# A change to a kernel

A Trainium2 kernel in Tile. Each change is traced through the code before it is run; then its result is given, and at the end why.

## The inputs

From the reference program:

~~~python
D_MODEL = 1024
BATCH = 1
SEQ = 512
DEPTH = 2
CHUNK = 64
N_A = max(1, DEPTH // 2)
N_B = DEPTH - N_A
GDN_HEADS = 8
GDN_HEAD_DIM = 128
GDN_WIDTH = GDN_HEADS * GDN_HEAD_DIM
CONV_WIDTH = 4
SB_HEADS = 16
SB_HEAD_DIM = 64
SB_WIDTH = SB_HEADS * SB_HEAD_DIM
Q_BLOCK = 128
EPS = 1e-6
DEPTH_2 = 1
ATT_HEADS = 16
ATT_KV_HEADS = 2
ATT_HEAD_DIM = 64
WINDOW = 128
ROPE_DIM = ATT_HEAD_DIM // 4
ROPE_THETA = 500000.0
ML_HEADS = 8
ML_QK_DIM = 64
ML_V_DIM = 128
ML_CHUNK = 64
GATE_CAP = 15.0
PEER_HEADS = 8
PEER_KEY_DIM = 128
N_KEYS = 128
N_EXPERTS = N_KEYS * N_KEYS
PEER_TOPK = 16
PEER_TOKEN_BLOCK = 128
ATT_Q_W = ATT_HEADS * ATT_HEAD_DIM
ATT_KV_W = ATT_KV_HEADS * ATT_HEAD_DIM
ML_QK_W = ML_HEADS * ML_QK_DIM
ML_V_W = ML_HEADS * ML_V_DIM
IN_SPLITS = (ATT_Q_W, ATT_KV_W, ATT_KV_W, ML_QK_W, ML_QK_W, ML_V_W, ML_HEADS, ML_HEADS, ML_V_W, D_MODEL, D_MODEL)
IN_WIDTH = ATT_Q_W + 2 * ATT_KV_W + 2 * ML_QK_W + 2 * ML_V_W + 2 * ML_HEADS + 2 * D_MODEL
def setup_inputs(seed=0):
    out = dict(first_inputs(seed))
    for name, value in second_inputs(seed + 1).items():
        if name != "x":
            out[name + "_2"] = value
    return out
def setup_inputs(seed=0):
    import zlib
    import numpy as np
    out = dict(_drawn_inputs(seed))
    spreads = {}
    factors = {'norm_g': 3.134,
     'o_gain_a': 4.105,
     'kv_norm_g': 5.047,
     'b_ada_kv': 3.674,
     'k_gain': 8.0,
     'q_gain_b': 8.0,
     'ml_i_bias_2': 64.0,
     'q_norm_gain_2': 37.782,
     'k_norm_gain_2': 33.661,
     'attn_sinks_2': 64.0,
     'ml_out_norm_gain_2': 30.4,
     'norm1_gain_2': 2.878,
     'norm2_gain_2': 8.0}
    for name, (base, spread) in spreads.items():
        noise = np.random.default_rng([zlib.crc32(name.encode()), seed]).standard_normal(out[name].shape)
        drawn = base * np.exp(spread * noise) if base else spread * noise
        out[name] = __import__('jax').numpy.asarray(drawn.astype(out[name].dtype))
    for name, factor in factors.items():
        out[name] = (out[name] * factor).astype(out[name].dtype)
    return out
~~~

## The kernel

This version passes the check below. Parts that the changes do not touch are left out, as marked.

~~~python
import math
from contextlib import ExitStack
import numpy as np
import concourse.bass as bass
import concourse.tile as tile
from concourse import mybir
from concourse._compat import with_exitstack
F32 = mybir.dt.float32
F32R = mybir.dt.float32r
I32 = mybir.dt.int32
U32 = mybir.dt.uint32
BF16 = mybir.dt.bfloat16
# ... lines 13 to 15 left out
P = 128
T = 512
D = 1024
KC = D // P
NT = T // P
EPS = 1e-6
NEG = -float(2.0 ** 100)
CONST = {n: i for i, n in enumerate((
    "id", "one", "bd", "nui", "sbm", "dcm", "str", "lv0", "lv1", "lv2", "lv3", "lv4", "lv5", "lv0t",
    "wp", "wc", "sel"))}
class Net:
    def __init__(self, ctx, tc, a, dump=None):
# ... lines 28 to 31 left out
        self.ps = ctx.enter_context(tc.tile_pool(name="ps", bufs=2, space=bass.MemoryType.PSUM))
# ... lines 33 to 40 left out
    def ring(self, blocks, raw, split, part=KC):
# ... lines 42 to 45 left out
        self.ws = self.wstack.enter_context(self.tc.tile_pool(name=f"ws{self.uid}", bufs=split, side="right"))
    def pj(self):
        if self.spare:
            tag = self.spare.pop(0)
            if tag != "pj":
                return self.pg(tag)
        self.uid += 1
        return self.ps.tile([P, 512], F32, tag="pj", name=f"pj{self.uid}")
    def psum(self, stack, **bufs):
        self.uid += 1
        self.pp = stack.enter_context(self.tc.tile_pool(name=f"pp{self.uid}", bufs=1, space=bass.MemoryType.PSUM))
        self.pbufs = bufs
        self.tag = next(iter(bufs))
    def pg(self, tag=None):
        self.uid += 1
        tag = tag or self.tag
        return self.pp.tile([P, 512], F32, tag=tag, name=f"{tag}{self.uid}", bufs=self.pbufs[tag])
# ... lines 63 to 74 left out
    def split(self, h, l, src, ea=None, eb=None):
        nc = self.nc
        if ea is None:
            nc.scalar.activation(h, src, AF.Copy)
        else:
            ea.tensor_copy(h, src)
        return (eb or nc.vector).tensor_tensor(l, src, h.bitcast(F32), op=ALU.subtract)
    def mm3(self, out, lh, ll, rh, rl, start, stop):
        mm = self.nc.tensor.matmul
        mm(out, lh, rh, start=start, stop=False)
        mm(out, lh, rl, start=False, stop=False)
        mm(out, ll, rh, start=False, stop=stop)
    def colsum(self, out, sq, n, first=True, last=True):
        for i in range(NT):
            self.nc.tensor.matmul(out[:, i:i + 1], sq[:, i * P:(i + 1) * P], self.ones[:, :1], start=first and i == 0,
                                  stop=last, skip_group_check=True)
    def rsqrt(self, pool, src, shape, scale, name, bufs=None):
        nc = self.nc
        n = math.prod(shape)
        v = pool.tile([P, n], F32, tag=f"rv{n}", name=f"rv_{name}", **({} if bufs is None else {"bufs": bufs}))
# ... lines 95 to 97 left out
    def rows_of(self, cols, psum=None):
        p = self.pg(psum)
# ... lines 100 to 102 left out
    def setup(self):
        nc, a, const = self.nc, self.a, self.const
        self.cols = const.tile([P, a["cols"].shape[1]], F32, name="cols")
# ... lines 106 to 127 left out
    def ada(self, pool, w, j, bias, out, off=False):
# ... lines 129 to 134 left out
        def two():
# ... lines 136 to 138 left out
        return two
    def rstd(self, pool, xT, name, psum=None):
# ... lines 141 to 148 left out
        return self.rows_of(v, psum)
# ... lines 150 to 162 left out
    def modnorm_block(self, pool, xT, r, scale, shift, H, L, name, k, tag="n", bufs=None):
        nc = self.nc
        n = pool.tile([P, T], F32, tag=tag, name=f"n_{name}{k}", **({} if bufs is None else {"bufs": bufs}))
# ... lines 166 to 170 left out
        self.split(H[:, k], L[:, k], n, eb=nc.gpsimd if k % 2 else nc.vector)
    def wtile(self, w, j0, n=2, ks=slice(0, KC)):
# ... lines 173 to 175 left out
        for j in range(n):
            raw = self.wr.tile([P, KC, P], F32, tag="raw", name=f"wr{self.uid}_{j}")
# ... lines 178 to 180 left out
        def at(k):
            f = k // self.part
            if f not in parts:
                fs = slice(max(f * self.part, ks.start), min((f + 1) * self.part, ks.stop))
                wh = self.ws.tile([P, self.blocks, self.part, P], F32R, tag="wh", name=f"wh{self.uid}")
                wl = self.ws.tile([P, self.blocks, self.part, P], F32R, tag="wl", name=f"wl{self.uid}")
                o = slice(fs.start - f * self.part, fs.stop - f * self.part)
                for j, raw in enumerate(raws):
                    self.split(wh[:, j, o], wl[:, j, o], raw[:, fs], eb=nc.gpsimd if self.uid % 9 else nc.vector)
# ... lines 190 to 193 left out
    def proj_T(self, w, j0, nblk, act, cb, ks=slice(0, KC)):
# ... lines 195 to 207 left out
    def proj_tok(self, w, j0, nblk, act, cb):
        H, L = act
        for g in range(0, nblk, 2):
            n = min(2, nblk - g)
            at = self.wtile(w, j0 + g, n)
            for i2 in range(0, NT, 2):
                p = self.pj()[:, :2 * n * P].rearrange("p (i c) -> p i c", i=2)
                for i in range(2):
                    tt = slice((i2 + i) * P, (i2 + i + 1) * P)
                    for k in range(KC):
                        self.mm3(p[:, i].rearrange("p (j c) -> p j c", j=n), H[:, k, tt], L[:, k, tt], *at(k), k == 0, k == KC - 1)
                cb(g, n, i2, p)
    def proj_small(self, w16, act, cb):
        H, L = act
        p = self.pg()
        for i in range(NT):
            for k in range(KC):
                self.mm3(p[:, i * 16:(i + 1) * 16], H[:, k, i * P:(i + 1) * P], L[:, k, i * P:(i + 1) * P],
                         w16[0][:, k], w16[1][:, k], k == 0, k == KC - 1)
        cb(p[:, :NT * 16].rearrange("p (i c) -> p i c", i=NT))
    def residual(self, w, act, gate, x_in, x_out, scratch=None, parts=(slice(0, KC),)):
        nc = self.nc
        held = {}
        def cb(j, p, first, last):
            src = x_in(j) if first else held.pop(j)
            out = x_out[:, j] if last else src
            if gate is None:
                nc.vector.tensor_tensor(out, src, p, op=ALU.add)
            else:
                nc.vector.scalar_tensor_tensor(out, p, gate[:, j:j + 1], src, op0=ALU.mult, op1=ALU.add)
            held[j] = out
            if last:
                held["sq"] = self.square(out, src if scratch is None else scratch(j), held.get("sq"), nc.vector)
        for ks in parts:
            self.proj_T(w, 0, KC, act, lambda j, p: cb(j, p, ks is parts[0], ks is parts[-1]), ks=ks)
        self.uid += 1
        self.rms = self.mean([held["sq"]], f"x{self.uid}")
COLS = {}
def _layout_cols(widths):
    o = 0
    for name, w in widths:
        COLS[name] = (o, w)
        o += w
    return o
_layout_cols([("norm_g", 16), ("b_ada", 48), ("kv_norm_g", 8), ("b_ada_kv", 16),
              ("conv_w", 96), ("o_gain", 1), ("k_gain", 1), ("q_gain", 1),
              ("norm1", 8), ("qn", 64), ("kn", 64), ("ml_gain", 8), ("norm2", 8),
              ("alog", 1), ("dtb", 1), ("mib", 1), ("mfb", 1), ("sink", 16), ("invf", 8)])
class Gdn(Net):
# ... lines 257 to 267 stand in the diff
        self.mods = self.const.tile([P, 64], F32, name="mods")
        m = lambda o, n=8: self.mods[:, o:o + n]
        self.mod0, self.mod1, self.modk = m(0, 24), m(24, 24), m(48, 16)
        with ExitStack() as st:
            self.ring(1, self.RAW, self.SB_, self.PART)
            self.psum(st, n=2, v0=1, v1=1, s0=1, s1=1)
            hp = st.enter_context(tc.tile_pool(name="g_h", bufs=1))
            rw = st.enter_context(tc.tile_pool(name="g_rows", bufs=1))
            ap = st.enter_context(tc.tile_pool(name="g_ada", bufs=2))
            ac = st.enter_context(tc.tile_pool(name="g_adac", bufs=1))
            hH = hp.tile([P, KC, T], F32R, tag="hH", name="hH")
            hL = hp.tile([P, KC, T], F32R, tag="hL", name="hL")
            act = (hH, hL)
            w = a["w_in_a"]
            rts = ExitStack()
            rt = rts.enter_context(tc.tile_pool(name="g_rt", bufs=1))
            with tc.tile_pool(name="g_t", bufs=2) as tmp, tc.tile_pool(name="g_ada0", bufs=self.A0) as ap0:
                xT = self.xtile("x0")
                self.ada_setup(ac, ap)
                for k in range(KC):
                    (nc.sync if k % 2 else nc.scalar).dma_start(xT[:, k], a["xT"][k * P:(k + 1) * P, :])
                first = {cb: (p, tmp.tile([P, KC, P], F32, name=f"w0_{cb}", bufs=1)) for cb, p in zip(
                    self.FIRST, (self.pj(), self.pj(), self.pg("s0"), self.pg("v0"), self.pg("v1")))}
                w16 = [tmp.tile([P, KC, 40], dt, name=f"w16{n}", bufs=1) for n, dt in (("", F32), ("h", F32R), ("l", F32R))]
                r = self.rstd(tmp, xT, "l0", psum="n")
                pba = self.pg("s1")
                sc = rw.tile([P, KC], F32, name="sc0")
                parts = {}
                for k in range(KC):
                    if k % 2 == 0:
                        for cb, (p, raw) in first.items():
                            nc.sync.dma_start(raw[:, k:k + 2], w[cb][:, k:k + 2])
                        if k == 0:
                            nc.sync.dma_start(w16[0], a["w16_a"])
                            self.split(w16[1], w16[2], w16[0])
                    for j in (8 + k, k):
                        self.ada(ap0, a["w_ada"][0], j, self.col("b_ada", j, 1), self.mod0[:, j:j + 1], j in self.OFF)()
                    nc.vector.scalar_tensor_tensor(sc[:, k:k + 1], self.mod0[:, 8 + k:9 + k], 1.0, self.col("norm_g", k, 1),
                                                   op0=ALU.add, op1=ALU.mult)
                    self.modnorm_block(tmp, xT, r, sc, self.mod0[:, :8], hH, hL, "l0", k)
                    for cb, (p, raw) in first.items():
                        if k % 2 == 0:
                            parts[cb] = [tmp.tile([P, 2, P], F32R, tag=f"w0{s}", name=f"w0{s}{cb}_{k}", bufs=self.WB) for s in "hl"]
                            self.split(*parts[cb], raw[:, k:k + 2], eb=nc.gpsimd)
# ... lines 312 to 314 left out
                first = {cb: p for cb, (p, _) in first.items()}
            self.spare = self.SPARE_0.split()
# ... lines 317 to 323 left out
            nc.scalar.activation(nea, self.col("alog")[:8], AF.Exp)
            nc.scalar.activation(t1, pa, AF.Abs, bias=dtb)
            nc.scalar.activation(t1, t1, AF.Exp, scale=-1.0)
# ... lines 327 to 333 left out
            nc.scalar.activation(t2, G, AF.Exp)
# ... lines 335 to 337 left out
            nc.scalar.activation(kd, kd, AF.Exp)
# ... lines 339 to 341 left out
            pc = self.pg("n")
# ... lines 343 to 349 left out
            self.split(rr[0:8], rr[32:40], G)
            self.split(rr[64:72], rr[96:104], beta)
            rts.close()
            self.hs = st.enter_context(tc.tile_pool(name="g_hs", bufs=1))
            hd = st.enter_context(tc.tile_pool(name="g_hd", bufs=1))
# ... lines 355 to 379 left out
            came = [self.ada(ap, *late.pop(0)) for _ in range(2)]
# ... lines 381 to 392 left out
            def project(h):
                for cb in range(h, 32, 8):
                    done = (lambda j, p: conv(cb, p)) if cb < 24 else lambda j, p: silu_z(h, p)
                    if cb in first:
                        done(0, first[cb])
# ... lines 398 to 412 left out
            for k in range(KC):
                self.split(oH[:, k], oL[:, k], oT[:, k])
# ... lines 415 to 420 left out
            class Out:
                def __getitem__(_, at):
# ... lines 423 to 429 left out
    def rep(self, j, rr):
        p = self.pg()
        self.nc.tensor.matmul(p, self.selr[:, j:j + 1].to_broadcast([P, P]), rr, start=True, stop=True)
        return p
    def gdn_head(self, hd, h, q, k, v, z, gcol, rows, oT):
        nc = self.nc
        dcm, strm, lvs, lv0t = self.masks
        mm = nc.tensor.matmul
        self.tag = "n"
        new = lambda tag, shape, bufs=1: hd.tile([P] + shape, F32, tag=tag, name=f"{tag}{h}", bufs=bufs)
        late = lambda tag, shape, bufs=1: self.hs.tile([P] + shape, F32, tag=tag, name=f"{tag}{h}", bufs=bufs)
# ... lines 441 to 443 left out
        ss = new("kss", [NT], 2)
        sq = new("sq", [T], 2)
        pk = self.pg()
        for i in range(NT):
            nc.tensor.transpose(pk[:, i * P:(i + 1) * P], k[:, i * P:(i + 1) * P], self.ident)
        for i in range(NT):
            tt = slice(i * P, (i + 1) * P)
# ... lines 451 to 455 left out
        kw, kd, vb = new("kw", [NT, P], 2), late("kd", [NT, P], 2), new("vb", [NT, P], 2)
# ... lines 457 to 459 left out
        kb = new("kb", [T])
        nc.vector.tensor_tensor(kb, k, self.rows_of(bk), op=ALU.mult)
        sq = new("sq", [T], 2)
        nc.scalar.activation(sq, q, AF.Square)
        p = self.pg()
# ... lines 465 to 468 left out
        eg = new("eg", [T])
        nc.scalar.activation(eg, pG, AF.Exp)
        A, B = late("A", [NT, P], 3), new("B", [NT, P], 2)
# ... lines 472 to 474 left out
        nc.scalar.activation(A, A, AF.Exp)
        nc.gpsimd.tensor_tensor(B, A, strm.unsqueeze(1).to_broadcast([P, NT, P]), op=ALU.mult)
        for i2 in range(0, NT, 2):
            p = self.pg().rearrange("p (i a c) -> p i a c", i=2, a=2)
            for i in range(2):
                tt = slice((i2 + i) * P, (i2 + i + 1) * P)
                for j, x in enumerate((kb, q)):
                    mm(p[:, i, j], k[:, tt], x[:, tt], start=True, stop=True)
# ... lines 483 to 490 left out
        p = self.pg()
# ... lines 492 to 495 left out
        p = self.pg()
        for i in range(NT):
            nc.tensor.transpose(p[:, i * P:(i + 1) * P], B[:, i], self.ident)
        Ls = new("Ls", [NT, P], 2)
# ... lines 500 to 502 left out
        X, XT = new(f"X{v}", [NT, P], 2), new(f"XT{v}", [NT, P])
# ... lines 504 to 507 left out
        for lv in range(1, 6):
            Lm = new(f"Lm{v}", [NT, P])
            nc.gpsimd.tensor_tensor(Lm, Ls, bc(lvs[lv]), op=ALU.mult)
            if lv > 1:
                pW = self.pg()
                for i in range(NT):
                    nc.tensor.transpose(pW[:, i * P:(i + 1) * P], X[:, i], self.ident)
                XT = new(f"XT{v}", [NT, P])
                nc.scalar.copy(XT, v4(pW))
            pY = self.pg()
            for i in range(NT):
                mm(pY[:, i * P:(i + 1) * P], Lm[:, i], X[:, i], start=True, stop=True)
            Y = new(f"Y{v}", [NT, P])
            nc.scalar.copy(Y, v4(pY))
            pZ = self.pg()
            for i in range(NT):
                mm(pZ[:, i * P:(i + 1) * P], XT[:, i], Y[:, i], start=True, stop=True)
            X2 = new(f"X{v}", [NT, P], 2)
# ... lines 526 to 528 left out
        p = self.pg()
        for i in range(NT):
            mm(p[:, i * P:(i + 1) * P], X[:, i], vb[:, i], start=True, stop=True)
        nc.scalar.copy(u, v4(p))
        p = self.pg()
        for i in range(NT):
            mm(p[:, i * P:(i + 1) * P], kw[:, i], X[:, i], start=True, stop=True)
# ... lines 536 to 539 left out
        ps = self.pg(f"s{h % 2}")
        S = None
        for c in range(T // 64):
            i, b = divmod(c, 2)
            pr, qr = slice(b * 64, b * 64 + 64), slice(64 - b * 64, 128 - b * 64)
            R, pS = ps[:, b * 256:b * 256 + P], ps[:, b * 256 + P:b * 256 + 256]
            if S is not None:
                mm(R, WQ[:, i, b].rearrange("p a c -> p (a c)"), S, start=True, stop=True, skip_group_check=True)
                nc.vector.tensor_tensor(u[pr, i], u[pr, i], R[pr], op=ALU.subtract)
                nc.scalar.copy(o[pr, i], R[qr])
            if c < T // 64 - 1:
                mm(pS, kd[pr, i], u[pr, i], start=True, stop=True, skip_group_check=True)
                S2 = late(f"S{h % 2}", [P], 2)
                if S is None:
                    nc.vector.tensor_copy(S2, pS)
                else:
                    nc.vector.scalar_tensor_tensor(S2, S, gl[:, c:c + 1], pS, op0=ALU.mult, op1=ALU.add)
                S = S2
        for i in range(NT):
            mm(ps[:, i * P:(i + 1) * P], A[:, i], u[:, i], start=True, stop=True, skip_group_check=True)
# ... lines 560 to 563 left out
        for _ in range(2):
            nc.vector.tensor_tensor(ss, ss, rq, op=ALU.mult)
        r = self.rsqrt(self.hs, ss, [NT], 1.0 / 128, f"o{h}", bufs=2)
        nc.vector.tensor_tensor(r, r, rq, op=ALU.mult)
        nc.gpsimd.tensor_tensor(o, o, r.unsqueeze(2).to_broadcast([P, NT, P]), op=ALU.mult)
        for i in range(NT):
            nc.tensor.transpose(ps[:, i * P:(i + 1) * P], o[:, i], self.ident)
        self.aside(nc.vector.scalar_tensor_tensor(oT[:, h], ps, self.ogh, z, op0=ALU.mult, op1=ALU.mult))
DH_SCALE = float(128 ** -0.5)
class Sb(Gdn):
    def headnorm(self, pool, name, gain, out, after=None, swap=None):
        nc = self.nc
        xs = {}
        def cb(g, n, i2, p):
            w = 2 * n
            x = pool.tile([P, T], F32, tag="nsq", name=f"nsq_{name}{g}_{i2}", bufs=3)[:, :w * 128]
            x = x.rearrange("p (i a b) -> p i a b", i=2, b=64)
            pv = p.rearrange("p i (a b) -> p i a b", b=64)
            nc.scalar.activation(x, pv, AF.Square)
            ss = pool.tile([P, 2, w], F32, tag=f"nss{w}", name=f"nss_{name}{g}_{i2}")
            nc.vector.tensor_reduce(ss, x, axis=AX.X, op=ALU.add)
            r = self.rsqrt(pool, ss.rearrange("p i a -> p (i a)"), [2 * w], 1.0 / 64, f"{name}{g}_{i2}")
            r = r.rearrange("p (i a) -> p i a", i=2).unsqueeze(3).to_broadcast([P, 2, w, 64])
            nc.vector.tensor_tensor(x, pv, r, op=ALU.mult)
            if after is not None:
                after(x, i2)
            xs[i2] = x
            if i2 < NT - 2:
                return
            for j in range(n):
                for which in (0, 1)[:1 if swap is None else 2]:
                    pT = self.pg(self.TT)
                    for t2 in range(0, NT, 2):
                        src = xs[t2][:, :, 2 * j:2 * j + 2]
                        if which:
                            sw = pool.tile([P, 2, 2, 64], F32, tag="nsw", name=f"nsw_{name}{g}_{t2}")
                            for e in range(2):
                                nc.gpsimd.tensor_copy(sw[:, :, e], src[:, :, 1 - e])
                            src = sw
                        for i in range(2):
                            t0 = (t2 + i) * P
                            nc.tensor.transpose(pT[:, t0:t0 + P], src[:, i].rearrange("p a b -> p (a b)"), self.ident)
                    nc.scalar.activation(swap if which else out(g + j), pT, AF.Copy, scale=gain)
        return cb
    def sb(self, x1):
# ... lines 609 to 616 stand in the diff
            big = lambda tag, name: hp.tile([P, KC, T], F32R, tag=tag, name=name)
            kH, kL, hH, hL = big("kH", "kH"), big("kL", "kL"), big("hH1", "hH1"), big("hL1", "hL1")
            idr, sbm, nui = self.load_const(kv, ("id", "sbm", "nui"), F32R)
            nones = kv.tile([P, P], F32R, name="nones")
            nc.vector.tensor_scalar(nones, self.ones, -1.0, None, op0=ALU.mult)
            r = self.rstd(wk, x1, "l1")
            tc.keep_in_program_order(nc.scalar.preload_act_table_set("natural_log_exp_and_others"))
            sk, sc = kv.tile([P, KC], F32, name="sck"), kv.tile([P, KC], F32, name="sc1")
            nc.vector.scalar_tensor_tensor(sk, self.modk[:, 8:16], 1.0, self.col("kv_norm_g"), op0=ALU.add, op1=ALU.mult)
            nc.vector.scalar_tensor_tensor(sc, self.mod1[:, 8:16], 1.0, self.col("norm_g", 8, 8), op0=ALU.add, op1=ALU.mult)
            qg = kv.tile([P, 1], F32, name="qg8")
            nc.vector.tensor_scalar(qg, self.col("q_gain"), 0.125, None, op0=ALU.mult)
            self.spare = self.SPARE_SB.split()
            self.modnorm(wk, x1, r, sk, self.modk[:, :8], kH, kL, "lk", "q1", 4)
            self.modnorm(wk, x1, r, sc, self.mod1[:, :8], hH, hL, "l1", "q1", 4)
            kT = kv.tile([P, KC, T], F32, name="kT")
            v = kv.tile([P, NT, D], F32, name="v")
            self.proj_tok(a["w_kv"], 0, 8, (kH, kL), self.headnorm(wk, "k", self.col("k_gain"), lambda j: kT[:, j]))
            self.proj_tok(a["w_kv"], 8, 8, (kH, kL),
                          lambda g, n, i, p: nc.scalar.copy(v[:, i:i + 2, g * P:(g + n) * P], p))
            oH, oL = big("kH", "oH1"), big("kL", "oL1")
            z = {}
            def silu_z(j, p):
                t = z[j] = wk.tile([P, T], F32, tag="z1", name=f"z1_{j}", bufs=3)
                nc.vector.tensor_scalar(t, p, -80.0, None, op0=ALU.max)
                nc.scalar.activation(t, t, AF.Exp, scale=-1.0)
                nc.scalar.activation(t, t, AF.Ln, bias=1.0)
                nc.scalar.activation(t, t, AF.Exp, scale=-1.0)
                nc.vector.tensor_tensor(t, t, p, op=ALU.mult)
            q = {}
            def query(j):
                q[j] = wk.tile([P, T], F32, tag="q1", name=f"q1_{j}", bufs=4)
                return q[j]
            for j2 in range(0, 8, 2):
# ... lines 651 to 703 stand in the diff
    GA, GM = (0, 0, 0, 8), (0, 0, 0, 8)
    def rope_tables(self, pool):
        nc = self.nc
        n = NT * 8
        pi = pool.tile([P, NT], I32, name="pos_i")
        nc.sync.dma_start(pi, self.a["pos"])
        pf = pool.tile([P, NT], F32, name="pos_f")
        nc.vector.tensor_copy(pf, pi)
        ang = pool.tile([P, NT, 8], F32, name="ang")
        nc.vector.tensor_tensor(ang, pf.unsqueeze(2).to_broadcast([P, NT, 8]),
                                self.col("invf").unsqueeze(1).to_broadcast([P, NT, 8]), op=ALU.mult)
        out = []
        for quarter in (0.25, 0.0):
            k = pool.tile([P, NT, 8], F32, name=f"turns{int(quarter * 4)}")
            r = pool.tile([P, NT, 8], F32, name=f"rope{int(quarter * 4)}")
            nc.vector.tensor_scalar(k, ang, 1.0 / (2 * math.pi), quarter, op0=ALU.mult, op1=ALU.add)
            nc.vector.tensor_scalar(k, k, ROUND, None, op0=ALU.add)
            nc.vector.tensor_scalar(k, k, ROUND, None, op0=ALU.subtract)
            if quarter:
                nc.vector.tensor_scalar(k, k, quarter, None, op0=ALU.subtract)
            src = ang
            for c in (TWO_PI_1, TWO_PI_2, TWO_PI_3):
                nc.vector.scalar_tensor_tensor(r, k, -c, src, op0=ALU.mult, op1=ALU.add)
                src = r
            nc.vector.tensor_scalar(r, r, 3.1415925, -3.1415925, op0=ALU.min, op1=ALU.max)
            nc.scalar.activation(r, r, AF.Sin)
            out.append(r)
        return out
    def rope(self, pool, cos, sin, gain, w):
        nc = self.nc
        def after(x, i2):
            g = gain.unsqueeze(1).unsqueeze(1).to_broadcast([P, 2, w, 64])
            nc.gpsimd.tensor_tensor(x, x, g, op=ALU.mult)
            c = cos[:, i2:i2 + 2].unsqueeze(2).to_broadcast([P, 2, w, 8])
            s = sin[:, i2:i2 + 2].unsqueeze(2).to_broadcast([P, 2, w, 8])
            t = pool.tile([P, 4, 2, w, 8], F32, tag=f"rope{w}", name="rope_t")
            x1, x2 = x[:, :, :, 0:8], x[:, :, :, 8:16]
            for k, (u, v) in enumerate(((x1, c), (x2, s), (x2, c), (x1, s))):
                nc.vector.tensor_tensor(t[:, k], u, v, op=ALU.mult)
            nc.vector.tensor_tensor(x1, t[:, 0], t[:, 1], op=ALU.subtract)
            nc.vector.tensor_tensor(x2, t[:, 2], t[:, 3], op=ALU.add)
        return after
    def window_pair(self, wk, j, qT, kTx, v, wmask, idr, aH, aL):
        nc = self.nc
        mm = nc.tensor.matmul
        kv = j // 4
        po = self.pg("x")
        sink = self.col("sink", 2 * j, 2).unsqueeze(1).to_broadcast([P, 2, 2])
        for t2 in range(0, NT, 2):
            small = lambda n: wk.tile([P, 2, 2], F32, tag=n, name=f"{n}{j}_{t2}", bufs=3)
            mx, den, sm = small("mx"), small("den"), small("sm")
            lg = []
            for e in range(2):
                L = self.pg("l").rearrange("p (i s) -> p i s", i=2)
                lg.append(L)
                pr = slice(e * 64, e * 64 + 64)
                for i in range(2):
                    tb = t2 + i
                    n = P if tb == 0 else 2 * P
                    mm(L[:, i], idr, wmask[tb > 0], start=True, stop=False)
                    mm(L[:, i, 2 * P - n:], qT[pr, tb * P:(tb + 1) * P], kTx[e == kv][pr, (tb + 1) * P - n:(tb + 1) * P],
# ... lines 765 to 769 left out
            nc.scalar.activation(den, den, AF.Exp)
            Pm = [wk.tile([P, 2, 2 * P], F32, tag="Pm", name=f"Pm{j}_{t2}_{e}", bufs=4) for e in range(2)]
            for e in range(2):
                for i in range(2):
                    nc.scalar.activation(Pm[e][:, i], lg[e][:, i], AF.Exp, bias=mx[:, i, e:e + 1], accum_out=sm[:, i, e:e + 1])
            nc.vector.tensor_tensor(den, den, sm, op=ALU.add)
            nc.vector.reciprocal(den, den)
            for e in range(2):
                pr = slice(e * 64, e * 64 + 64)
                pT = self.pg("pt")
# ... lines 780 to 787 left out
                PT = wk.tile([P, 4, P], F32, tag="PT", name=f"PT{j}_{e}_{t2}")
# ... lines 789 to 791 left out
                for i in range(2):
                    tb = t2 + i
                    n = min(tb + 1, 2)
                    for b in range(n):
                        mm(po[pr, tb * P:(tb + 1) * P], v[:, tb + 1 - n + b, kv * 64:kv * 64 + 64], PT[:, k],
                           start=b == 0, stop=b == n - 1)
                        k += 1
        self.split(aH[:, j], aL[:, j], po)
    def gate_rows(self, rows, rw, tmp, act):
# ... lines 801 to 803 left out
        self.split(w16[1], w16[2], w16[0])
        p = self.pg()
# ... lines 806 to 810 left out
        row = lambda n, w=T: rest.pop() if w == T else rt.tile([8, w], F32, name=f"m_{n}")
# ... lines 812 to 818 left out
        nc.scalar.activation(t, f, AF.Abs)
        nc.scalar.activation(t, t, AF.Exp, scale=-1.0)
# ... lines 821 to 843 left out
        nc.scalar.activation(wi, wi, AF.Exp)
        nc.vector.tensor_tensor(ch(ws), ch(av), bc(ml), op=ALU.subtract)
        nc.scalar.activation(ws, ws, AF.Exp)
        nc.vector.tensor_tensor(b, b, M, op=ALU.add)
        nc.scalar.activation(b, b, AF.Exp, scale=-2.0)
        nc.vector.tensor_scalar(M, M, -1.0, None, op0=ALU.mult)
        pc = self.pg()
# ... lines 851 to 858 left out
        self.split(rr[0:8], rr[32:40], M)
        self.split(rr[64:72], rr[96:104], wi)
# ... lines 861 to 864 left out
    def mlstm_pair(self, wk, j, qT, kT, mv, gcol, rr, selp, dcm, mo, hH, hL):
        nc = self.nc
        mm = nc.tensor.matmul
        v4 = lambda t: t.rearrange("p (i c) -> p i c", i=NT)
        new = lambda tag, shape, bufs=2: wk.tile([P] + shape, F32, tag=tag, name=f"{tag}_{j}", bufs=bufs)
        p = self.pg()
        mm(p, selp[:, j].rearrange("p e c -> p (e c)"), rr, start=True, stop=True)
        qd = new("mqd", [2, T])
        for e in range(2):
            pr = slice(e * 64, e * 64 + 64)
            nc.gpsimd.memset(qd[64 - e * 64:128 - e * 64, e], 0.0)
            nc.vector.tensor_tensor(qd[pr, e], qT[pr], p[pr], op=ALU.mult)
        dc = new("mdc", [8])
        nc.vector.tensor_copy(dc, p.rearrange("p (n c) -> p n c", c=64)[:, :, 63])
        p = self.pg()
        for i in range(NT):
            nc.tensor.transpose(p[:, i * P:(i + 1) * P], kT[:, i * P:(i + 1) * P], self.ident)
        kw = new("mkw", [NT, 2, 64])
# ... lines 883 to 885 left out
        for e in range(2):
            h = 2 * j + e
            pr = slice(e * 64, e * 64 + 64)
            pm = self.rep(h, rr)
            W = new("mW", [NT, P])
# ... lines 891 to 893 left out
            nc.scalar.activation(W, W, AF.Exp)
            p = self.pg()
            for i in range(NT):
                mm(p[:, i * P:(i + 1) * P], kT[pr, i * P:(i + 1) * P], qT[pr, i * P:(i + 1) * P], start=True, stop=True)
            PT[e] = new("mPT", [NT, P], 3)
            nc.vector.tensor_tensor(PT[e], v4(p), W, op=ALU.mult)
        num = [self.pg("num")[:, :3 * (P + 1)].rearrange("p (g c) -> p g c", c=P + 1) for _ in range(3)]
        at = lambda i, e: num[(2 * i + e) // 3][:, (2 * i + e) % 3]
        C = None
        for c in range(T // 64):
            i, b = divmod(c, 2)
            sr = slice(b * 64, b * 64 + 64)
            ct = slice(c * 64, c * 64 + 64)
            for e in range(2):
                if b == 0:
                    mm(at(i, e), PT[e][:, i], mv[:, i, e], start=(2 * i + e) % 3 == 0, stop=True, skip_group_check=True)
                if C is not None:
                    mm(at(i, e)[sr], qd[:, e, ct], C, start=False, stop=True, skip_group_check=True)
            if c < T // 64 - 1:
                pC = self.pg("pc")[:, :P + 1]
                for e in range(2):
                    mm(pC[e * 64:e * 64 + 64], kw[sr, i, e], mv[sr, i, e], start=True, stop=True)
                C2 = new("mC", [P + 1], 3)
# ... lines 917 to 921 left out
        d2, ss = new("md2", [NT, 2]), new("mss", [NT, 2])
        o = new("mo_t", [2 * NT, P], 1)
# ... lines 924 to 938 left out
        for e in range(2):
            p = self.pg()
            for i in range(NT):
                nc.tensor.transpose(p[:, i * P:(i + 1) * P], o[:, 2 * i + e], self.ident)
            x = new("msq", [T])
            nc.vector.scalar_tensor_tensor(x, p, self.mlgh[:, 2 * j + e:2 * j + e + 1], mo(2 * j + e), op0=ALU.mult, op1=ALU.mult)
            self.split(hH[:, 2 * j + e], hL[:, 2 * j + e], x)
    def second(self, x):
        nc, tc, a = self.nc, self.tc, self.a
        w = a["w_in"]
        with ExitStack() as st:
            hp = st.enter_context(tc.tile_pool(name="c_h", bufs=1))
            ct = st.enter_context(tc.tile_pool(name="c_c", bufs=1))
# ... lines 952 to 957 left out
            rw = st.enter_context(tc.tile_pool(name="m_rw", bufs=1))
            self.ring(2, 2, *self.S2)
            qk = st.enter_context(tc.tile_pool(name="m_qk", bufs=2))
# ... lines 961 to 967 left out
            with ExitStack() as s1:
                self.TT = "t"
                self.psum(s1, l=3, x=1, t=1, pt=1)
                wk = s1.enter_context(tc.tile_pool(name="c_wk", bufs=2))
                c1 = s1.enter_context(tc.tile_pool(name="c_c1", bufs=1))
                idr, wp, wc = self.load_const(c1, ("id", "wp", "wc"), F32R)
                wmask = c1.tile([P, 2, 2 * P], F32R, name="wmask")
# ... lines 975 to 979 left out
                cos, sin = self.rope_tables(c1)
                r = self.rstd(wk, x, "l2")
                self.spare = self.SPARE_2.split()
                self.modnorm(wk, x, r, self.col("norm1"), None, hH, hL, "l2", "qT", 4)
                kT, kTs = c1.tile([P, T], F32, name="kT2"), c1.tile([P, T], F32, name="kTs2")
                v = c1.tile([P, NT, P], F32, name="v2")
                knorm = self.headnorm(wk, "ak", 1.0, lambda j: kT, self.rope(wk, cos, sin, self.col("kn"), 2), kTs)
# ... lines 987 to 991 left out
                def query(j):
                    q[j] = wk.tile([P, T], F32, tag="qT", name=f"qT{j}", bufs=4)
                    return q[j]
                def gates(c0, out, todo, n):
# ... lines 996 to 999 left out
                    if n:
                        j0 = todo[0]
                        self.proj_T(w, c0 + j0, n, act, lambda j, p: gate(j0 + j, p))
                        del todo[:n]
                todo = list(range(KC))
                for j2 in range(0, 8, 2):
                    self.proj_tok(w, j2, 2, act, self.headnorm(wk, f"aq{j2}", 0.125, lambda j: query(j2 + j),
                                                               self.rope(wk, cos, sin, self.col("qn"), 4)))
                    for j in (j2, j2 + 1):
                        self.window_pair(wk, j, q[j], {True: kT, False: kTs}, v, wmask, idr, aH, aL)
                    if j2 == 2:
                        gcol, rr, selp = self.gate_rows(mix, rw, c1, act)
# ... lines 1012 to 1014 left out
            with ExitStack() as s2:
                self.psum(s2, w=2, num=3, pc=1)
                self.mlgh = rw.tile([P, 8], F32, name="mlgh")
                nc.vector.tensor_scalar(self.mlgh, self.col("ml_gain"), 0.5, None, op0=ALU.mult)
                wk = s2.enter_context(tc.tile_pool(name="m_wk", bufs=2))
# ... lines 1020 to 1050 left out
            for k in range(KC):
                self.split(xH[:, k], xL[:, k], mix[:, k])
# ... lines 1053 to 1055 left out
class Peer(Second):
    NH, K = 8, 16
# ... lines 1058 to 1065 left out
    def peer(self, x, out, dense, sparse):
        nc, tc, a = self.nc, self.tc, self.a
        NH, K = self.NH, self.K
        ND = len(dense)
        N = ND * P
        with ExitStack() as st:
            self.ring(2, 3, *self.S3)
            c = st.enter_context(tc.tile_pool(name="p_c", bufs=1))
            dram = st.enter_context(tc.tile_pool(name="p_dram", bufs=1, space=bass.MemoryType.DRAM))
            s1 = ExitStack()
            self.psum(s1, s=2, m=3, c=1)
# ... lines 1077 to 1089 left out
            self.gp = st.enter_context(tc.tile_pool(name="p_g", bufs=self.LAG + 2))
            qT = s1.enter_context(tc.tile_pool(name="p_q", bufs=1)).tile([P, NH, T], F32, name="pqT")
            with tc.tile_pool(name="p_t", bufs=2) as tmp:
                r = self.rstd(tmp, x, "l3")
                self.spare = self.SPARE_P.split()
                for k in range(KC):
                    n = tmp.tile([P, T], F32, tag="n", name=f"n_l3{k}")
                    nc.vector.scalar_tensor_tensor(n, x[:, k], self.col("norm2", k, 1), r, op0=ALU.mult, op1=ALU.mult)
                    self.split(nH[:, k], nL[:, k], n, eb=nc.gpsimd if k % 2 else nc.vector)
                    for i in sparse:
                        p = self.pg("m")
# ... lines 1101 to 1104 left out
                self.proj_T(a["peer_w_query"], 0, 8, (nH, nL), lambda j, p: nc.scalar.copy(qT[:, j], p))
            self.wstack.close()
            self.raw = st.enter_context(tc.tile_pool(name="p_raw", bufs=3, side="right"))
            self.tab = st.enter_context(tc.tile_pool(name="p_tab", bufs=2, side="right"))
            self.ww = st.enter_context(tc.tile_pool(name="p_w", bufs=3, side="right"))
            self.act = nH[:, :, dense[0] * P:dense[0] * P + N], nL[:, :, dense[0] * P:dense[0] * P + N]
            wk = s1.enter_context(tc.tile_pool(name="p_wk", bufs=1))
# ... lines 1112 to 1131 left out
            for i in sparse:
                gate, d1, d2 = self.peer_pick(wk, i, qT, keys, small)
# ... lines 1134 to 1141 left out
            for i in dense:
                self.rate = self.SLOW
                gate, d1, d2 = self.peer_pick(wk, i, qT, keys, small)
# ... lines 1145 to 1148 left out
            self.psum(st, acc=6)
            self.combine(st, x, dense, G, out, wait)
# ... lines 1151 to 1158 left out
    def peer_pick(self, wk, i, qT, keys, small):
        nc = self.nc
        NH, K = self.NH, self.K
        new = lambda tag, shape, dt=F32, bufs=1: wk.tile([P] + shape, dt, tag=tag, name=f"{tag}_{i}", bufs=bufs)
        ts, ti = new("ts", [NH, 2, K], bufs=2), new("ti", [NH, 2, K], U32)
        for h4 in range(0, NH, 4):
            for p in range(2):
                pr = slice(p * 64, p * 64 + 64)
                ps = self.pg("s")
                for h in range(4):
                    nc.tensor.matmul(ps[:, h * P:(h + 1) * P], qT[pr, h4 + h, i * P:(i + 1) * P], keys[pr, h4 + h], start=True, stop=True)
                sc = wk.tile([P, 4, P], F32, tag="sc", name=f"sc{i}_{h4}_{p}", bufs=2)
                nc.scalar.copy(sc, ps.rearrange("p (h c) -> p h c", h=4))
                self.fill(self.PICK / 16)
                for h in range(4):
                    self.top16(wk, ts[:, h4 + h, p], ti[:, h4 + h, p], sc[:, h], P, f"a{i}_{h4 + h}_{p}")
        NC = 4 * K + 12 * 4
        cand = new("cand", [NH, NC])
# ... lines 1177 to 1180 left out
        best, pos = new("best", [NH, K]), new("pos", [NH, K], U32)
        for h in range(NH):
            self.fill(self.PICK / 16)
            self.top16(wk, best[:, h], pos[:, h], cand[:, h], NC, f"b{i}_{h}")
        gate = new("gate", [NH, K], bufs=2)
        nc.vector.tensor_tensor(gate, best, best[:, :, 0:1].to_broadcast([P, NH, K]), op=ALU.subtract)
        nc.scalar.activation(gate, gate, AF.Exp)
        sm = new("gsum", [NH])
# ... lines 1189 to 1191 left out
        tif = new("tif", [NH, 2, K], BF16)
        nc.vector.tensor_copy(tif, ti)
        pf = pos.rearrange("p h k -> p (h k)")
        digit = new("digit", [2, NH * K], U32)
        wide = new("wide", [3, NH * K])
# ... lines 1197 to 1200 left out
        place = new("place", [2, NH, K], BF16)
# ... lines 1202 to 1207 left out
        for half in range(2):
            hot = new("hot", [NH, K, K], BF16)
            nc.vector.tensor_tensor(hot.rearrange("p h k c -> p (h k) c"),
                                    place[:, half].rearrange("p h k -> p (h k)").unsqueeze(2).to_broadcast([P, NH * K, K]),
                                    small.unsqueeze(1).to_broadcast([P, NH * K, K]), op=ALU.is_equal)
            nc.vector.tensor_tensor(hot, hot, tif[:, :, half].unsqueeze(2).to_broadcast([P, NH, K, K]), op=ALU.mult)
            o = new(f"part{half}", [NH, K], bufs=2)
# ... lines 1215 to 1221 left out
    def gate_matrix(self, wk, dram, i, gate, d1, d2, iota, iota8):
# ... lines 1223 to 1225 left out
        p = self.pg("c")
# ... lines 1227 to 1232 left out
        for tg in range(P // TG):
            stage = wk.tile([P, P, TG], F32, tag="stage", name=f"stage{i}_{tg}", bufs=2)
            for t8 in range(0, TG, 8):
                self.fill(self.BUILD / 16)
                tt = slice(tg * TG + t8, tg * TG + t8 + 8)
                one = wk.tile([P, 8, P], F32, tag="one", name=f"one{i}_{tg}_{t8}", bufs=2)
                nc.vector.tensor_tensor(one, iota.unsqueeze(1).to_broadcast([P, 8, P]),
                                        sl[:, 0, tt].unsqueeze(2).to_broadcast([P, 8, P]), op=ALU.is_equal)
                hot = wk.tile([P, P, 8], BF16, tag="hot2", name=f"hot{i}_{tg}_{t8}", bufs=2)
                nc.vector.tensor_tensor(hot, iota8, slb[:, tt].unsqueeze(1).to_broadcast([P, P, 8]), op=ALU.is_equal)
                two = wk.tile([P, 8, P], F32, tag="two", name=f"two{i}_{tg}_{t8}", bufs=2)
                nc.gpsimd.tensor_tensor(two, hot.rearrange("p j t -> p t j"),
                                        sl[:, 2, tt].unsqueeze(2).to_broadcast([P, 8, P]), op=ALU.mult)
                for t4 in range(0, 8, 4):
                    pm = self.pg("m")
                    for t in range(4):
                        nc.tensor.matmul(pm[:, t * P:(t + 1) * P], one[:, t4 + t], two[:, t4 + t], start=True, stop=True)
# ... lines 1250 to 1257 left out
    def gather(self, n, pool=None, vector=None):
        nc, tc = self.nc, self.tc
        behind = lambda ins: ExitStack() if ins is None else tc.issue_after(ins.ins)
        for _ in range(n):
            if self.gs:
                i, name, s = self.gs.pop(0)
                idx = self.gstate[i][1]
                g = self.gp.tile([P, D], F32, tag="g", name=f"g{name}{i}_{s}")
# ... lines 1266 to 1284 left out
    def table(self, pool, name, j, eb):
# ... lines 1286 to 1289 left out
        return h, l, self.split(h, l, raw, eb=eb)
    def activations(self, j, N, eb=None):
        wh, wl, pool = self.table(self.tab, "down", j, eb or self.nc.gpsimd)
        pa = self.pj()[:, :N]
        for k in range(KC):
            ks = slice(k * P, (k + 1) * P)
# ... lines 1296 to 1299 left out
    def combine(self, st, x, dense, G, out, wait):
        nc, tc, a = self.nc, self.tc, self.a
        mm = nc.tensor.matmul
        JG, TG, ND = self.JG, self.TG, len(dense)
        N = ND * P
        up = st.enter_context(tc.tile_pool(name="p_up", bufs=3))
        wk = st.enter_context(tc.tile_pool(name="p_k", bufs=2))
        po = [[self.pg("acc") for _ in range(2)] for _ in dense]
        for z, i in enumerate(dense):
            for k in range(KC):
                mm(po[z][k // 4][:, k % 4 * P:(k % 4 + 1) * P], x[:, k, i * P:(i + 1) * P], self.ident,
                   start=k % 4 == 0, stop=False, skip_group_check=True)
# ... lines 1312 to 1318 left out
        for n, (_, j) in enumerate(order):
# ... lines 1320 to 1336 left out
            self.split(h, l, w)
            for z in range(ND):
                zs = slice(z * P, (z + 1) * P)
                for b in range(2):
                    bs = slice(b * T, (b + 1) * T)
                    for lh, rh in ((h, uh), (h, ul), (l, uh)):
                        mm(po[z][b], lh[:, zs], rh[:, bs], start=False, stop=n == P - 1 and rh is uh and lh is l, skip_group_check=True)
# ... lines 1344 to 1348 left out
        for z, i in enumerate(dense):
            o = self.raw.tile([P, D], F32, tag="raw", name=f"o{i}")
            for b in range(2):
                (nc.scalar.copy if b else nc.vector.tensor_copy)(o[:, b * T:(b + 1) * T], po[z][b])
# ... lines 1353 to 1361 left out
def consts():
    n = np.arange(128)
    p, f = n[:, None], n[None, :]
    same = (p // 64) == (f // 64)
# ... lines 1366 to 1371 left out
    B.append(np.where(p < f, 0.0, NEG))
    B.append(np.where((p <= f) & same, 0.0, NEG))
# ... lines 1374 to 1378 left out
    B.append(np.where(f > p, 0.0, NEG))
    B.append(np.where(f <= p, 0.0, NEG))
# ... lines 1381 to 1388 left out
def columns(i):
# ... lines 1390 to 1397 left out
    two = lambda v: np.concatenate([np.ravel(v)] * 2)
    row = lambda v: np.broadcast_to(np.asarray(v, f32).reshape(1, -1), (128, np.size(v)))
    parts = [col(i["norm_g"]), col(i["b_ada"]), col(i["kv_norm_g"]), col(i["b_ada_kv"]),
             col(i["conv_w_a"][0]), col(i["o_gain_a"]), col(two(i["k_gain"])), col(two(i["q_gain_b"])),
# ... lines 1402 to 1406 left out
def blocks(w):
    r, c = w.shape
# ... lines 1409 to 1411 left out
def rows40(w):
    o = np.zeros((128, 8, 40), np.float32)
    o[:, :, :8], o[:, :, 32:] = np.split(rows16(w), 2, axis=2)
    return o
def turned(w):
    return np.ascontiguousarray(w.T.reshape(-1, 128, w.shape[0]))
# ... lines 1418 to 1437 left out
def kernel(**inputs):
# ... lines 1439 to 1442 left out
    for name, x in arrays(inputs).items():
        feed[f"in_{name}"] = x
        args[name] = nc.dram_tensor(f"in_{name}", x.shape, mybir.dt.from_np(x.dtype), kind="ExternalInput").ap()
# ... lines 1446 to 1450 left out
~~~

## The check

Each version is built for the chip and then run in the instruction-level simulator with its race detector on. The run must end, and the outputs must be finite and agree with the reference within bounds. A version can fail by a data race, a semaphore race, a deadlock, NaN or inf, wrong values, a read of memory that it has not written, or a refusal by the build. The simulator fills memory that was never written with NaN and refuses most reads of bytes that still belong to an earlier tile. Tile gives a tile its slot at its first write; tiles of one tag take their slots in the order in which the code first writes them, while other ready work may be reordered; a deadlock over slots is found when the kernel is built. The race detector takes semaphore waits and drains, with what follows from them, as order. Queue order serves between TensorE's matmuls and transposes, except in the row-tile case below; on another engine it does not order a compute instruction's write after an earlier compute instruction's read, whatever the distance. It also counts as data races, when nothing orders them, two engines on one PSUM bank and 32-partition quadrant, reads included; two matmuls from different row tiles of one tiling mode into one bank and quadrant; and two Pool instructions in which different Q7 cores both read or both write the same 16 partitions, the cores being counted from each operand's start partition. A wait on an engine's compute instruction covers its earlier compute instructions. Most reads of SBUF or PSUM bytes last written under another tensor's name are refused, padding included.

## Change 1, to the kernel above

~~~diff
--- before.py
+++ after.py
@@ -257,11 +257,11 @@
     SPARE_SB, SPARE_2, SPARE_P = "pj pj l l", "pj pj l l", "pj pj s s"
     RAW, SB_, PART = 3, 3, 2
     FIRST, OFF, A0, WB, SPARE_0, SQ = (0, 8, 16), (), 12, 6, "v0", 8
-    LT = 0
+    SP = 5
     YB = 8
     EARLY_A, EARLY_OUT = (slice(0, 7), slice(7, 8)), (slice(0, 6), slice(6, 8))
     RATE, LV = 1.0, 100
-    S1, S2, S3, R1 = (4, 4), (6, 2), (3, 4), 4
+    S1, S2, S3, R1 = (3, 4), (6, 2), (3, 4), 3
     def gdn(self):
         nc, tc, a = self.nc, self.tc, self.a
         H_, DH = 8, 128
@@ -609,8 +609,8 @@
         nc, tc, a = self.nc, self.tc, self.a
         with ExitStack() as st:
             self.ring(2, self.R1, *self.S1)
-            self.psum(st, **({"l": 5, "x": 1} if self.LT else {"l": 4, "x": 1, "t": 1}))
-            self.TT = "l" if self.LT else "t"
+            self.psum(st, l=6)
+            self.TT = "l"
             hp = st.enter_context(tc.tile_pool(name="s_h", bufs=1))
             kv = st.enter_context(tc.tile_pool(name="s_kv", bufs=1))
             wk = st.enter_context(tc.tile_pool(name="s_wk", bufs=2))
@@ -651,53 +651,55 @@
                 self.proj_tok(a["w_in_b"], j2, 2, (hH, hL), self.headnorm(wk, f"q{j2}", qg, lambda j: query(j2 + j)))
                 self.proj_T(a["w_in_b"], 8 + j2, 2, (hH, hL), lambda j, p: silu_z(j2 + j, p))
                 for j in (j2, j2 + 1):
-                    po = self.pg("x")
-                    for e in range(2):
-                        self.sb_head(wk, 2 * j + e, kT[:, j], q[j], v, po, idr, sbm, nui, nones)
+                    po = self.sb_pair(wk, j, kT[:, j], q[j], v, idr, sbm, nui, nones)
                     nc.vector.tensor_tensor(z[j], po, z[j], op=ALU.mult)
                     self.split(oH[:, j], oL[:, j], z[j])
             self.residual(a["w_out_b"], (oH, oL), self.mod1[:, 16:24], lambda j: x1[:, j], x1,
                           lambda j: wk.tile([P, T], F32, tag="nsq", name=f"sqx2_{j}", bufs=3), self.EARLY_OUT)
             self.dump("x2", x1)
         return x1
-    def sb_head(self, wk, h, kT, qT, v, po, idr, sbm, nui, nones):
+    def sb_pair(self, wk, j, kT, qT, v, idr, sbm, nui, nones):
         nc = self.nc
         mm = nc.tensor.matmul
-        pr = slice(h % 2 * 64, h % 2 * 64 + 64)
-        banks = {0: self.pg(), 1: self.pg(), 2: self.pg()}
-        where = {0: (0, 0), 1: (1, 0), 2: (2, 0), 3: (1, 384)}
-        width = {0: 512, 1: 512, 2: 256}
-        reg = lambda t, b: t[where[b][0]][:, where[b][1]:where[b][1] + (NT - b) * P]
-        sp, spH, spL, wt = {}, {}, {}, {}
-        for k in (1, 2, 0):
-            first = True
-            for b in ((1, 3) if k == 1 else (k,)):
-                R = reg(banks, b)
-                mm(R, kT[pr, b * P:(b + 1) * P], qT[pr, b * P:], start=first, stop=False, skip_group_check=True)
-                mm(R[:, :P], idr, sbm, start=False, stop=True, skip_group_check=True)
-                first = False
-            n = width[k]
-            L_ = banks[k][:, :n]
-            new = lambda tag, dt=F32, bufs=1: wk.tile([P, n], dt, tag=f"{tag}{k}", name=f"{tag}{k}_{h}", bufs=bufs)
-            s = sp[k] = new("sp", F32, 2)
-            nc.scalar.activation(s, L_, AF.Abs)
+        half = [slice(e * 64, e * 64 + 64) for e in range(2)]
+        names = ("b0", "b1", "c0", "c1", "a0", "a1")
+        bank = {n: self.pg()[:, :256 if n < "d" and n > "c" else T] for n in names}
+        def reg(t, e, b):
+            o = 384 if b == 3 else 0
+            return t[f"{'abcb'[b]}{e}"][:, o:o + (NT - b) * P]
+        for two in (((0, 1), (1, 1)), ((0, 3), (1, 2)), ((1, 3), (0, 2)), ((0, 0), (1, 0))):
+            for e, b in two:
+                mm(reg(bank, e, b), kT[half[e], b * P:(b + 1) * P], qT[half[e], b * P:],
+                   start=b != 3, stop=False, skip_group_check=True)
+            for e, b in two:
+                mm(reg(bank, e, b)[:, :P], idr, sbm, start=False, stop=True, skip_group_check=True)
+        sH, sL, wt = {}, {}, {}
+        new = lambda tag, n, dt=F32, bufs=1: wk.tile([P, bank[n].shape[1]], dt, tag=tag, name=f"{tag}_{n}_{j}", bufs=bufs)
+        for n in names:
+            s = new("spc", n, F32, 2) if n[0] == "c" else new("sp", n, F32, self.SP)
+            nc.scalar.activation(s, bank[n], AF.Abs)
             nc.scalar.activation(s, s, AF.Exp, scale=-1.0)
             nc.scalar.activation(s, s, AF.Ln, bias=1.0)
-            nc.vector.scalar_tensor_tensor(s, L_, 0.0, s, op0=ALU.max, op1=ALU.add)
-            spH[k], spL[k] = new("sH", F32R), new("sL", F32R)
-            self.split(spH[k], spL[k], s, ea=nc.vector if k else None, eb=nc.gpsimd if k == 2 else nc.vector)
-        for k in (1, 2, 0):
-            for b in ((1, 3) if k == 1 else (k,)):
+            nc.vector.scalar_tensor_tensor(s, bank[n], 0.0, s, op0=ALU.max, op1=ALU.add)
+            sH[n], sL[n] = new(f"sH{n}", n, F32R), new(f"sL{n}", n, F32R)
+            self.split(sH[n], sL[n], s, ea=nc.vector if n < "b" else None, eb=nc.gpsimd if n[0] == "c" else nc.vector)
+        for n in names:
+            e = int(n[1])
+            for b in {"a": (0,), "b": (1, 3), "c": (2,)}[n[0]]:
                 for b2 in range(b, NT):
                     m = nui if b2 == b else nones
-                    R = reg(banks, b)[:, (b2 - b) * P:]
-                    for s in (spH, spL):
-                        mm(R, m, reg(s, b2), start=False, stop=True, skip_group_check=True)
-            n = width[k]
-            wt[k] = wk.tile([P, n], F32, tag=f"sp{k}", name=f"wt{k}_{h}", bufs=2)
-            nc.scalar.activation(wt[k], banks[k][:, :n], AF.Exp)
+                    R = reg(bank, e, b)[:, (b2 - b) * P:]
+                    for s in (sH, sL):
+                        mm(R, m, reg(s, e, b2), start=False, stop=True, skip_group_check=True)
+            wt[n] = wk.tile([P, bank[n].shape[1]], F32, tag="spc" if n[0] == "c" else "sp", name=f"wt{n}_{j}",
+                            bufs=2 if n[0] == "c" else self.SP)
+            nc.scalar.activation(wt[n], bank[n], AF.Exp)
+        po = self.pg()
         for b in range(NT):
-            mm(po[pr, b * P:], v[:, b, h * 64:(h + 1) * 64], reg(wt, b), start=b == 0, stop=b == NT - 1)
+            for e in range(2):
+                h = 2 * j + e
+                mm(po[half[e], b * P:], v[:, b, h * 64:(h + 1) * 64], reg(wt, e, b), start=b == 0, stop=b == NT - 1)
+        return po
 TWO_PI_1, TWO_PI_2, TWO_PI_3 = 6.28125, 0.0019350051879882812, 3.019916050561733e-07
 ROUND = 1.5 * 2.0 ** 23
 class Second(Sb):
~~~

### Trace

1. The hunks, in order.
   - Class constants: `LT` goes and `SP = 5` comes; `S1` goes from (4, 4) to (3, 4), `R1` from 4 to 3.
   - PSUM pool of `sb`: tags l, x, t (4+1+1) become `l=6`, and `TT` is "l".
   - Call site: two `sb_head` calls into a preallocated `po` become one `sb_pair` that returns `po`.
   - `sb_head` becomes `sb_pair`: six banks for both heads, new tags `sp` (SP bufs), `spc` (2), `sH{n}`/`sL{n}` (1 each), and final products interleaved over e.

2. PSUM space. `ps` holds `pj` with 2 buffers, one 2 KiB bank each; `l=6` brings the total to 8 banks of 8. The old 4+1+1 was also six. Tags requested in this phase: `pg()` uses `self.tag`, reset by `psum` to "l"; `headnorm` uses `self.TT` = "l"; `SPARE_SB` holds "pj pj l l". No printed line here asks for "x" or "t". `second` sets its own `TT` and pool. The tags close.

3. SBUF growth, in bytes per partition. Old: sp0, sp1, sp2 at 2 buffers are 2*(2048+2048+1024) = 10240, and sH/sL another 10240: 20480. New: `sp` 5*2048 = 10240, `spc` 2*1024 = 2048, sH/sL 2*(4*2048+2*1024) = 20480: 32768. Growth is 12288. Released: one split slot for `wh` and `wl`, each 2*4*128*4 = 4096, so 8192; one raw buffer `[P, KC, P]` of 4096, taking `R1` as the raw count. That is 12288, an exact balance. The `wr` allocation itself is in a left-out line.

4. Can the smaller rings lock? `wtile` with n=2 takes two raws; with 3 slots the next call takes slot 2, then slot 0, which is released once the first call's splits end. Those splits wait on nothing later. `second` runs `ring(2, 2, ...)`. For the split ring with part 4, k=0..7 needs f=0 and f=1: two live pairs out of three, and `proj_tok` rereads both for i2=0 and 2. The next group's f=0 takes slot 2, and its f=1 waits for matmuls of the old group that precede it. No cycle.

5. Bank widths and regions. `256 if n < "d" and n > "c" else T`: "c0" and "c1" give 256, the a and b names give 512. `reg`: b=0 is a, columns 0:512; b=1 is b, 0:384; b=3 is b, 384:512; b=2 is c, 0:256. Every column of every sliced bank is thus written before `Abs` reads it, and the `c` tiles have 256 columns. In bounds.

6. Does a `start` erase another region's bits? First trip: (0,1) starts b0 over 0:384 and (1,1) starts b1; the `idr` products add 128 columns. Second: (0,3) has `start=False` into b0 384:512; bits there were cleared by the first start over the whole bank, so it overwrites. (1,2) starts c1. Third: (1,3) into b1, likewise, and (0,2) starts c0. Last: a0 and a1 start over 512 columns. No bank receives a second start, so the later `start=False` corrections add where bits are set. The Trainium skill's PSUM page gives the rule: clear by bank and quadrant, then overwrite where clear and add where set.

7. Row tiles: do two different row tiles meet in one bank? kT and qT with `half[0]` use rows 0-63 and write only b0, c0, a0; `half[1]` writes only b1, c1, a1. `idr` is a full 128-row product. Neighbouring e=0 and e=1 products hit different banks. When a slot changes head in the next pair, ScalarE's reads and the release stand between. Closed by the e in the bank name.

8. Order of slots in "l". Allocation is b0, b1, c0, c1, a0, a1, but first writes go b0, b1, c1, c0, a0, a1. Slots are given at first write, so the difference is harmless. `po` is the seventh tile: it needs a bank freed by `nc.scalar.activation(wt[n], bank[n], AF.Exp)`, which depends only on earlier matmuls. In the next pair five banks can be had while `po` lives; the sixth waits for the vector multiply of `po` with `z[j]`, which needs nothing later. `pT` and spared projection tiles are released by callbacks before. No cycle.

9. Slots of `sp`. First writes: s b0, b1, a0, a1 into slots 0-3, wt b0 into 4, wt b1 into 0 after s b0's split has read it, wt a0 into 1, wt a1 into 2. Next pair: s b0 into 3, s b1 into the first slot that the `po` products free. The products need all four b/a wt tiles together, and slots 4, 0, 1, 2 hold them. `spc` with 2: s c0, s c1, then wt c0 takes the first after its split, wt c1 the second. Every wait points backwards.

10. Correction products. For b0: b=1 with b2=1, 2, 3 reads sH b0 0:384, c0 0:256, b0 384:512 into R of widths 384, 256, 128. For a1, b2=0..3 reads a1, b1, c1, b1 with 512, 384, 256, 128. Widths match, and all six sH and sL tiles are written in the preceding loop, under the same names. Single-buffered sH tiles are rewritten in the next pair, after their matmul readers by release.

11. Engines. `split` for c has `eb=nc.gpsimd` with s and h in SBUF; PSUM is read only by ScalarE and VectorE. `scalar_tensor_tensor` takes one PSUM operand. For a, VectorE casts; for b and c, ScalarE copies. Legal placement.

12. Final products: e=0 and e=1 groups are open together in `po`. The e=0 start writes partitions 0-63, quadrants 0 and 1; the e=1 start writes 64-127, quadrants 2 and 3. For b=1, e=0 adds into 128:512 with its bits intact. Can the e=1 start clear e=0? The PSUM page states that groups in different quadrants of a bank are independent and that column tiles may share a bank on disjoint partitions. Both are K=128, so there is no row-tile split. These calls carry no `skip_group_check`; a builder that tracked groups by bank alone could object, but no printed line shows that.

13. Values. The term order per bank is a score plus mask, softplus, then negative sums over b2, as before, with e in place of h % 2, and `h = 2 * j + e` selects the v columns. `po` spans both halves before the multiply. `wt` and `v` are both F32.

14. Forecast. No fault follows from the steps. The riskiest new access is the interleaved pair of accumulation groups in `po`, closed by `po[half[e], b * P:]`, which keeps each head in its own quadrants. Space balances exactly, and the slot chains point backwards. The version is expected to pass, with small doubt over the unseen group check.

Verdict before the run: it passes the check (chance of passing: 84 in 100).

### Result

The version passed the check.

## Why change 1 passed

A near version failed with a data race:

~~~text
PsumBankConflict: PSUM bank conflict (core 0): PE WRITE(l415_6371) and the earlier PE WRITE(l415_6371) both use PSUM bank 2, partitions 0-31, and nothing orders them: the earlier instruction is PE instruction #2898 and engine PE is only synchronized with PE instructions through #2862. PSUM collision: two Tensor Engine matmuls from different row tiles (stationary operands at SBUF partitions 64 and 0, tiling mode 64x128) write the same PSUM bank quadrant (partitions 0-127 and 0-127) without ordering. The PE array runs different row tiles of one tiling mode concurrently; on trn2 this is NRT error 1004 (PSUM_COLLISION) at 4 or more fp32 columns per matmul and silently wrong sums at 1-2 columns.
[cut]
~~~

From that version to this one (the hunks that bear on the fault; 5 others are left out):

~~~diff
--- before.py
+++ after.py
@@ -661,23 +659,23 @@
             self.dump("x2", x1)
         return x1
-    def sb_pair(self, wk, j, kT, qT, v, po, idr, sbm, nui, nones):
+    def sb_pair(self, wk, j, kT, qT, v, idr, sbm, nui, nones):
         nc = self.nc
         mm = nc.tensor.matmul
         half = [slice(e * 64, e * 64 + 64) for e in range(2)]
-        names = ("b0", "b1", "c", "a0", "a1")
-        bank = {n: self.pg() for n in names}
+        names = ("b0", "b1", "c0", "c1", "a0", "a1")
+        bank = {n: self.pg()[:, :256 if n < "d" and n > "c" else T] for n in names}
         def reg(t, e, b):
-            n, o = {0: (f"a{e}", 0), 1: (f"b{e}", 0), 2: ("c", e * 256), 3: (f"b{e}", 384)}[b]
-            return t[n][:, o:o + (NT - b) * P]
+            o = 384 if b == 3 else 0
+            return t[f"{'abcb'[b]}{e}"][:, o:o + (NT - b) * P]
         for two in (((0, 1), (1, 1)), ((0, 3), (1, 2)), ((1, 3), (0, 2)), ((0, 0), (1, 0))):
             for e, b in two:
                 mm(reg(bank, e, b), kT[half[e], b * P:(b + 1) * P], qT[half[e], b * P:],
-                   start=(e, b) not in ((0, 3), (1, 3), (0, 2)), stop=False, skip_group_check=True)
+                   start=b != 3, stop=False, skip_group_check=True)
             for e, b in two:
                 mm(reg(bank, e, b)[:, :P], idr, sbm, start=False, stop=True, skip_group_check=True)
         sH, sL, wt = {}, {}, {}
-        new = lambda tag, n, dt=F32, bufs=1: wk.tile([P, T], dt, tag=tag, name=f"{tag}_{n}_{j}", bufs=bufs)
+        new = lambda tag, n, dt=F32, bufs=1: wk.tile([P, bank[n].shape[1]], dt, tag=tag, name=f"{tag}_{n}_{j}", bufs=bufs)
         for n in names:
-            s = new("sp", n, F32, self.SP)
+            s = new("spc", n, F32, 2) if n[0] == "c" else new("sp", n, F32, self.SP)
             nc.scalar.activation(s, bank[n], AF.Abs)
             nc.scalar.activation(s, s, AF.Exp, scale=-1.0)
~~~

The place most easily broken is the 64-row score product `mm(reg(bank, e, b), kT[half[e], ...], ...)`: e=0 has its stationary operand at partition 0, e=1 at 64, and each writes all 128 output partitions. Two of them in one bank are two row tiles in the same quadrants.

The passing version puts e into every bank name: `return t[f"{'abcb'[b]}{e}"][:, o:o + (NT - b) * P]`, with `c0` and `c1` in `names`. No score tile then receives both halves of the rows.

The near version had one tile `c`, addressed by `2: ("c", e * 256)`, so (1, 2) and then (0, 2) wrote one bank. Its message fits: both writes are to `l415`, stationary operands at 64 and 0, mode 64x128. Among the "l" tiles only `c` takes 64-row products of both heads, which fixes the pair. The disjoint columns and the two full-row `idr` products between them did not count as order.

The deciding rule is in the message: different row tiles of one tiling mode in one bank quadrant need ordering. The Trainium skill's PSUM page agrees and leaves the synchronisation to software. Whether the intervening `idr` products would prevent a collision on a chip is not run.

The trace in hindsight. The forecast was right. Step 7 decided it: it asked whether two row tiles meet in one bank and closed that by the e in the bank name, which is exactly what the near version lacked for `c`. Step 14 named the interleaved `po` groups as the riskiest access instead; step 12 had closed those by quadrant. The 12288 bytes of step 3 and the widths of step 10 recount the same. Step 3 rested on the left-out `wr` allocation, and step 12 left open a group check by bank alone; the pass settles both for the build and the simulator.

To carry over. When two heads whose stationary operands start at partitions 0 and 64 are interleaved, check for every PSUM bank quadrant that its 64-row products of one tiling mode all come from one half, or that a wait or an explicit drain orders those of different halves; disjoint columns of a shared bank do not separate row tiles.
